# A change to a kernel

A Trainium2 kernel in Tile for eight cores. Each change is traced through the code before it is run; then its result is given, and at the end why.

## The inputs

From the reference program:

~~~python
D_MODEL = 2048
BATCH = 1
SEQ = 256
DEPTH = 1
CTX_LEN = 256
GRID_W = 64
Q_BLOCK = 128
ROPE_THETA = 10000.0
NORM_EPS = 1e-6
MLA_HEADS = 8
MLA_Q_LORA = 768
MLA_KV_LORA = 512
MLA_NOPE = 128
MLA_ROPE = 64
MLA_V = 128
GQA_HEADS = 8
GQA_KV_HEADS = 2
GQA_HEAD_DIM = 128
D_FF = 5632
CONV_W = 3
N_BRANCH = 2
KV_COLS = MLA_KV_LORA + MLA_ROPE + 2 * GQA_KV_HEADS * GQA_HEAD_DIM
Q_COLS = MLA_Q_LORA + GQA_HEADS * GQA_HEAD_DIM
GATE_COLS = N_BRANCH * D_MODEL
IN_COLS = KV_COLS + Q_COLS + GATE_COLS
KV_SPLITS = [MLA_KV_LORA, MLA_KV_LORA + MLA_ROPE, MLA_KV_LORA + MLA_ROPE + GQA_KV_HEADS * GQA_HEAD_DIM]
kernel_name = "hybrid_mla_gqa_convffn_dit_prefix"
_drawn_inputs = setup_float32
def setup_float32(seed: int = 0) -> dict:
    key = jax.random.key(0)
    ks = jax.random.split(key, 24)
    f32 = jnp.float32
    def nrm(k, shape, scale):
        return jax.random.normal(k, shape, f32) * scale
    def gain(k, shape):
        return 1.0 + 0.01 * jax.random.normal(k, shape, f32)
    L, D = DEPTH, D_MODEL
    return {
        "x": nrm(ks[0], (BATCH, SEQ, D), 1.0),
        "c": nrm(ks[1], (BATCH, D), 1.0),
        "ctx": nrm(ks[2], (BATCH, CTX_LEN, D), 1.0),
        "c_ctx": nrm(ks[3], (D,), 0.5),
        "w_ada": nrm(ks[4], (L, D, 6 * D), 0.5 * D ** -0.5),
        "b_ada": nrm(ks[5], (L, 6 * D), 0.01),
        "norm1_g": gain(ks[6], (L, D)),
        "w_in": nrm(ks[7], (L, D, IN_COLS), D ** -0.5),
        "mla_q_norm_g": gain(ks[8], (L, MLA_Q_LORA)),
        "w_q_up": nrm(ks[9], (L, MLA_Q_LORA, MLA_HEADS * (MLA_NOPE + MLA_ROPE)), MLA_Q_LORA ** -0.5),
        "mla_kv_norm_g": gain(ks[10], (L, MLA_KV_LORA)),
        "w_kv_up": nrm(ks[11], (L, MLA_KV_LORA, MLA_HEADS * (MLA_NOPE + MLA_V)), MLA_KV_LORA ** -0.5),
        "gqa_q_norm_g": gain(ks[12], (L, GQA_HEAD_DIM)),
        "gqa_k_norm_g": gain(ks[13], (L, GQA_HEAD_DIM)),
        "w_br_a": nrm(ks[14], (L, MLA_HEADS * MLA_V, D), (MLA_HEADS * MLA_V) ** -0.5),
        "w_br_b": nrm(ks[15], (L, GQA_HEADS * GQA_HEAD_DIM, D), (GQA_HEADS * GQA_HEAD_DIM) ** -0.5),
        "w_out": nrm(ks[16], (L, D, D), D ** -0.5),
        "norm2_g": gain(ks[17], (L, D)),
        "w_up": nrm(ks[18], (L, D, 2 * D_FF), D ** -0.5),
        "conv_w": nrm(ks[19], (L, CONV_W, 2 * D_FF), CONV_W ** -0.5),
        "conv_b": nrm(ks[20], (L, 2 * D_FF), 0.01),
        "w_down": nrm(ks[21], (L, D_FF, D), D_FF ** -0.5),
        "final_norm_g": gain(ks[22], (D,)),
    }
def setup_float32(seed=0):
    import zlib
    import numpy as np
    out = dict(_drawn_inputs(seed))
    spreads = {}
    factors = {'ctx': 4.397,
     'c_ctx': 3.467,
     'b_ada': 6.384,
     'norm1_g': 8.0,
     'mla_q_norm_g': 8.0,
     'w_q_up': 4.285,
     'mla_kv_norm_g': 8.0,
     'gqa_q_norm_g': 8.0,
     'gqa_k_norm_g': 8.0,
     'norm2_g': 8.0,
     'conv_b': 8.0,
     'final_norm_g': 5.664}
    for name, (base, spread) in spreads.items():
        noise = np.random.default_rng([zlib.crc32(name.encode()), seed]).standard_normal(out[name].shape)
        drawn = base * np.exp(spread * noise) if base else spread * noise
        out[name] = __import__('jax').numpy.asarray(drawn.astype(out[name].dtype))
    for name, factor in factors.items():
        out[name] = (out[name] * factor).astype(out[name].dtype)
    return out
def setup_inputs():
    return {k: jnp.asarray(v).astype(jnp.bfloat16) for k, v in setup_float32(0).items()}
~~~

## The kernel

This version passes the check below. Parts that the changes do not touch are left out, as marked.

~~~python
import numpy as np
import ml_dtypes
import concourse.bass as bass
import concourse.tile as tile
from concourse import mybir
F32 = mybir.dt.float32
BF = mybir.dt.bfloat16
H = mybir.dt.float16
I32 = mybir.dt.int32
ACT = mybir.ActivationFunctionType
ALU = mybir.AluOpType
AX = mybir.AxisListType
P = 128
EPS = 1e-6
RG = [list(range(8))]
# ... lines 16 to 30 left out
def _tables():
# ... lines 32 to 52 left out
    I = np.eye(128, dtype=np.float32)
# ... lines 54 to 57 left out
    rotk = np.zeros((128, 128), np.float32)
    rotk[:64, :64] = Ra.T
    rotk[:64, 64:] = Ra.T
    blk = np.kron(np.eye(32, dtype=np.float32), np.ones((4, 4), np.float32))
    c1 = np.concatenate([I, one, blk], 1)
    c2 = np.concatenate([Rb.T, dup, rotk, np.concatenate([Ca, Sa], 0), np.concatenate([Ca, Ca], 0),
                         np.concatenate([Sa, Sa], 0), Cb, Sb], 1)
    return c1.astype(np.float16), c2.astype(np.float16)
def kernel(tc, ins, outs):
# ... lines 67 to 69 left out
    c1d = nc.inline_tensor(c1np, name="const_a")
    c2d = nc.inline_tensor(c2np, name="const_b")
    sy, ve, sc, pe, gp = nc.sync, nc.vector, nc.scalar, nc.tensor, nc.gpsimd
# ... lines 73 to 81 stand in the diff
        def T(shape, dt, name, tag=None):
            return sb.tile(shape, dt, name=name, tag=tag or name)
        def mm_bank(name="mmb"):
            return ps.tile([P, 512], F32, name=name, tag="mm", bufs=6)
        def tr_bank(dt, n, name="trb"):
            return ps.tile([P, n], dt, name=name, tag="tr", bufs=2)
        G1 = T([P, 8224], H, "G1")
        G2 = T([P, 6240], H, "G2")
        G3 = T([P, 4160], H, "G3")
        g_ada1 = T([P, 8, 64], F32, "g_ada1")
        g_ada2 = T([P, 512], F32, "g_ada2")
        def blk(G, lo, n):
            return G[:, lo:lo + 8 * n].rearrange("p (r f) -> p r f", r=8)
        g_xn = [blk(G1, 4096 * i, 512) for i in range(2)]
        g_y = [blk(G1, 2048 * i, 256) for i in range(2)]
        g_f = [blk(G1, 4096 + 2064 * i, 258) for i in range(2)]
        g_u = blk(G2, 0, 520)
        g_c = blk(G2, 4160, 260)
# ... lines 100 to 106 stand in the diff
                                  reason="queue order")
        held = {"ctl": []}
        def load(dst, src, after=(), eng=None):
# ... lines 110 to 118 stand in the diff
        load(cc_[:, 1, :], ins["c_ctx"][:].rearrange("(p j) -> p j", j=2))
        wada_d = ins["w_ada"][0].rearrange("(p j) c -> p j c", j=2)
        adaw = []
        for ch in range(6):
            adaw.append(T([P, 2, 2048], BF, "adaw%d" % ch, tag=["A1", "A0", "A2", "A3", "big5", "wu0"][ch]) if ch < 2 else None)
        def load_ada(ch, after=()):
# ... lines 125 to 133 stand in the diff
        id32 = T([P, P], F32, "id32")
        blk32 = T([P, P], F32, "blk32")
        ve.tensor_copy(blk32[:], c1[:, 256:384])
        ve.tensor_copy(idb[:], ident)
        ve.tensor_copy(id32[:], ident)
        r_sp = sy.partition_id()
        win = ins["w_in"][0].rearrange("(j p) c -> p j c", p=P)
        wu = [T([P, 16, 256], BF, "wu0"), T([P, 16, 128], BF, "wu2"), T([P, 16, 128], BF, "wu3")]
# ... lines 142 to 146 left out
        r0 = 0
        voff = {}
        for n, k in (("norm1_g", 16), ("mla_kv_norm_g", 4), ("gqa_k_norm_g", 1), ("gqa_k_norm_g", 1), (None, 2),
                     ("mla_q_norm_g", 6), (None, 2)):
            if n is not None:
                load(v2[r0:r0 + k, :], ins[n][0].rearrange("(b p) -> b p", p=P))
                voff.setdefault(n, (0, r0))
# ... lines 154 to 160 stand in the diff
            kw = dict(rearrange="R p S f -> S p R f") if a2a else dict(repeat="R p f -> S p R f")
            if src.dtype == H:
                src, d32 = src.bitcast(F32), dst.bitcast(F32)
            else:
# ... lines 165 to 196 stand in the diff
            pxv = mm_bank("pxv")
            for b in range(4):
                pe.matmul(pxv[:, b * 128:(b + 1) * 128], xr[:, v, b * 128:(b + 1) * 128], dg[:, v, :], start=True, stop=True)
            px.append(pxv)
        for h in range(2):
            for v in range(2):
                o = xnt[:, h * 512:(h + 1) * 512].rearrange("p (q b v t) -> p v q b t", q=2, b=4, v=2)[:, v]
                i = px[v][:].rearrange("p (b t q) -> p q b t", b=4, q=4)[:, 2 * h:2 * h + 2]
                for q in range(2):
                    if v == 0:
                        ve.tensor_copy(o[:, q], i[:, q])
                    else:
# ... lines 209 to 217 stand in the diff
        cf = T([P, 2, 2], F32, "cf")
        ve.tensor_tensor(cf[:], cc_[:], ce[:].rearrange("p (v j) -> p v j", v=2), ALU.mult)
        ve.tensor_copy(sct[:, :, 0:2].rearrange("p j v -> p v j"), cf[:])
        ve.tensor_tensor(sct[:, :, 2:4].rearrange("p j v -> p v j"), cf[:], sct[:, :, 0:2].rearrange("p j v -> p v j"), ALU.subtract)
        pa = mm_bank("pa")
        for ch in (1, 0):
# ... lines 224 to 233 left out
        v1t = T([P, 96], F32, "v1t")
        pv = tr_bank(BF, 1024, "pv")
# ... lines 236 to 238 left out
        pv = tr_bank(BF, 1024, "pv")
# ... lines 240 to 242 left out
        def vcol(n, i=0, k=1):
            w, o = voff[n]
            return vt[w][:, o + i:o + i + k]
        ug = T([P, 3], F32, "ug")
        ve.tensor_copy(ug[:, 0:2], v2t[:, bass.ds(ve.snap((r_ve // 2) * 2 + voff["mla_kv_norm_g"][1]), 2)])
# ... lines 248 to 255 stand in the diff
            ve.tensor_tensor(am[:, v, 16:32], s1v[:, v, 0:16], v1t[:, 0:16], ALU.add)
            ve.tensor_tensor(am[:, v, 0:16], s1v[:, v, 16:32], v1t[:, 16:32], ALU.add)
            ve.scalar_tensor_tensor(am[:, v, 0:16], am[:, v, 0:16], 1.0, vcol("norm1_g", 0, 16), ALU.add, ALU.mult)
        z = T([P, 16, 512], H, "z")
# ... lines 260 to 268 left out
        half = pe.snap((r_pe % 2) * 256)
        lat6 = pe.snap(256 - (r_pe // 6) * (1 - r_pe // 7) * 256)
        def stats(pstile, dstbuf):
            sq = wk.tile([P, 256], H, name="sq", tag="sq")
            sc.activation(sq[:], pstile[:, 0:256], ACT.Square)
            pt = tr_bank(F32, 512, "pst")
# ... lines 275 to 360 stand in the diff
        tmp = wk.tile([P, 256], F32, name="ropet", tag="f32t", bufs=4)
# ... lines 362 to 457 stand in the diff
        pe.matmul(prk[:, 0:256], rotk, g_c[0:64, 7, 0:256], start=True, stop=True)
        kp = T([P, 512], H, "kp")
        sc.activation(kp[:, 0:256], pd[:, 0:256], ACT.Copy)
        t1 = wk.tile([P, 256], F32, name="ropet", tag="f32t", bufs=4)
        t2 = wk.tile([P, 256], F32, name="ropeu", tag="f32u")
# ... lines 463 to 480 stand in the diff
            for b in range(16):
# ... lines 482 to 543 stand in the diff
            po = mm_bank("pwo")
            for jj in range(2):
# ... lines 546 to 552 stand in the diff
            pt = tr_bank(F32, 512, "pts")
            for t in range(2):
# ... lines 555 to 560 stand in the diff
            for m in range(2):
                pe.transpose(pxn[:, t * 256 + m * 128:t * 256 + m * 128 + 128], x1[:, m, t * 128:(t + 1) * 128], id32[:])
        sc.activation(x1n, pxn[:].rearrange("p (t d) -> p t d", t=2), ACT.Copy)
        pfg = bcast_rows(vcol("fg", 0, 2), 2, "pfg")
        fgb = late[:, 2048:2304]
        sc.activation(fgb, pfg[:, 0:256], ACT.Copy)
        r2p = T([P, 2, 2], F32, "r2p")
        r2n = T([P, 2], F32, "r2n")
# ... lines 569 to 579 stand in the diff
            sc.activation(z2[:, j, :], zt[:], ACT.Identity, bias=sh2[:, j:j + 1])
        hT = T([P, 6, 256], H, "hT")
        abuf = {}
        def conv_tile(m, pu):
            t1 = wk.tile([P, 256], F32, name="cv", tag="f32t", bufs=4)
            o = t1[:]
            c = [vcol("cv%d" % k, m) for k in range(4)]
            sc.activation(o, pu[:, 0:256], ACT.Identity, bias=c[3], scale=c[1])
            ve.scalar_tensor_tensor(o[:, 1:256], pu[:, 0:255], c[0], o[:, 1:256], ALU.mult, ALU.add)
            ve.scalar_tensor_tensor(o[:, 0:255], pu[:, 1:256], c[2], o[:, 0:255], ALU.mult, ALU.add)
            if m <= 5:
                a = late[:, m * 256:m * 256 + 256]
                n = 128 if m < 5 else 64
                sc.activation(a[0:n, :], o[0:n, :], ACT.Tanh, scale=0.5)
# ... lines 594 to 604 stand in the diff
                pe.matmul(banks[m][:, 0:256], wup[j // 4][:, j % 4, m * 128:(m + 1) * 128], z2[:, j, :], start=j == 0, stop=j == 15)
        for m in range(6):
            conv_tile(m, banks[m])
        for m in range(6, 11):
            pu = mm_bank("pup")
            for j in range(16):
# ... lines 611 to 619 stand in the diff
        sc.activation(g2b, pg2[:, 0:256], ACT.Copy)
        syb = T([P, 2, 8, 256], H, "syb", tag="big5")
        ofb = T([P, 2, 2048], BF, "ofb", tag="wg1")
        ks = (0, 1, 2, 3, 5, 4)
        for tt in range(2):
            py = [mm_bank("py") for c in range(4)]
            for k in ks:
# ... lines 627 to 632 stand in the diff
                    ve.tensor_copy(dst, py[c][:])
                else:
                    sc.activation(dst, py[c][:], ACT.Copy)
            gather(g_y[tt], syb[:, tt], 13 + tt, a2a=True)
        sf = T([P, 2, 258], H, "sf")
        x2 = late[:, 3584:4096].rearrange("p (t d) -> p t d", t=2)
        for tt in range(2):
# ... lines 640 to 642 left out
            ve.tensor_tensor(x2[:, tt, :], pz[:, 0:256], g2b, ALU.mult)
            ve.tensor_tensor(x2[:, tt, :], x2[:, tt, :], x1n[:, tt, :], ALU.add)
            sq = wk.tile([P, 256], H, name="sq", tag="sq")
            sc.activation(sq[:], x2[:, tt, :], ACT.Square, accum_out=sf[:, tt, 256:258].bitcast(F32))
            ve.tensor_tensor(sf[:, tt, 0:256], x2[:, tt, :], fgb, ALU.mult)
            gather(g_f[tt], sf[:, tt, :], 15 + tt)
# ... lines 649 to 655 stand in the diff
~~~

## The check

Each version is built for the chip and then run in the instruction-level simulator with its race detector on. The run must end, and the outputs must be finite and agree with the reference within bounds. A version can fail by a data race, a semaphore race, a deadlock, NaN or inf, wrong values, a read of memory that it has not written, or a refusal by the build. The simulator fills memory that was never written with NaN and refuses most reads of bytes that still belong to an earlier tile. Tile gives a tile its slot at its first write; tiles of one tag take their slots in the order in which the code first writes them, while other ready work may be reordered; a deadlock over slots is found when the kernel is built.

## Change 1, to the kernel above

~~~diff
--- before.py
+++ after.py
@@ -73,9 +73,10 @@
     r_sc = sc.partition_id()
     r_pe = pe.partition_id()
     r_ve = ve.partition_id()
+    r_gp = gp.partition_id()
     from contextlib import ExitStack
     with ExitStack() as es:
-        es.enter_context(tc.manual_schedule(engines={mybir.EngineType.SP}))
+        es.enter_context(tc.manual_schedule(engines={mybir.EngineType.SP, mybir.EngineType.PE, mybir.EngineType.Activation}))
         sb = es.enter_context(tc.tile_pool(name="sb", bufs=1))
         ps = es.enter_context(tc.tile_pool(name="ps", bufs=1, space=bass.MemoryType.PSUM))
         wk = es.enter_context(tc.tile_pool(name="wk", bufs=2))
@@ -100,7 +101,7 @@
         g_m = [blk(G2, 2048 * i, 256) for i in range(2)]
         g_o = [blk(G3, 2048 * i, 256) for i in range(2)]
         g_x1 = [blk(G3, 2080 * i, 260) for i in range(2)]
-        g_a2, g_a5 = blk(g_ada2, 0, 48), blk(g_ada2, 384, 16)
+        g_a2, g_a5, g_ag = blk(g_ada2, 0, 16), blk(g_ada2, 128, 32), blk(g_ada2, 384, 16)
         def dep(ins_, after):
             for a in after:
                 tc.add_manual_dep(ins_.ins, a.ins.name, mybir.DependencyInfo(mybir.DependencyClass.Sync, mybir.DependencyReason.DATA),
@@ -110,9 +111,11 @@
             i = (eng or sy).dma_start(out=dst, in_=src)
             dep(i, list(after))
             return i
+        c1 = T([P, 384], H, "c1")
+        load(c1[:], c1d[:], eng=sc)
         xr = T([P, 2, 512], BF, "xr")
         load(xr[:, 0, :], ins["x"][0, bass.ds(r_sc * 32, 32), :].rearrange("t (q f) -> (t q) f", q=4), eng=sc)
-        sc.preload_act_table_set("exp_and_others")
+        sc.preload_act_table_set("natural_log_exp_and_others")
         load(xr[:, 1, :], ins["ctx"][0].rearrange("t (q f) -> (t q) f", q=4))
         cc_ = T([P, 2, 2], BF, "cc")
         load(cc_[:, 0, :], ins["c"][0].rearrange("(p j) -> p j", j=2))
@@ -125,9 +128,7 @@
             if ch >= 2:
                 adaw[ch] = T([P, 2, 2048], BF, "adaw%d" % ch, tag=["A1", "A0", "A2", "A3", "big5", "wu0"][ch])
             return load(adaw[ch][:], wada_d[:, :, ch * 2048:(ch + 1) * 2048], after)
-        c1 = T([P, 384], H, "c1")
         load_ada(1)
-        load(c1[:], c1d[:])
         load_ada(0)
         ident, ones = c1[:, 0:128], c1[:, 128:256]
         idb = T([P, P], BF, "idb")
@@ -154,7 +155,7 @@
             r0 += k
         assert r0 == 32
         es.enter_context(nc.allow_low_precision(reason="fp16 activations"))
-        cm = tc.collective(replica_groups=RG, sems=17, shared_outs=[G1[:], G2[:], G3[:], g_ada1[:], g_ada2[:]])
+        cm = tc.collective(replica_groups=RG, sems=18, shared_outs=[G1[:], G2[:], G3[:], g_ada1[:], g_ada2[:]])
         cc = es.enter_context(cm)
         sems = list(cc.sems)
         def gather(dst, src, i, a2a=False):
@@ -165,32 +166,31 @@
                 d32 = dst
             inc = cc.remote_dma_broadcast_einops(d32, src, remote_sem=sems[i], **kw)
             cc.wait_inc(sems[i], inc, acquire=[dst])
-        def rsqrt(dst, src, scale, n, post=1.0):
-            x = wk.tile([P, 4], F32, name="rsx", tag="rsx")
-            h = wk.tile([P, 4], F32, name="rsh", tag="rsh")
-            y = wk.tile([P, 4], F32, name="rsy", tag="rsy")
-            xs, hs, ys = x[:, 0:n], h[:, 0:n], y[:, 0:n]
-            ve.tensor_scalar(xs, src, scale, EPS, ALU.mult, ALU.add)
-            ve.tensor_scalar(ys.bitcast(I32), xs.bitcast(I32), 1, None, ALU.logical_shift_right)
-            ve.tensor_scalar(ys.bitcast(I32), ys.bitcast(I32), -1.0, float(0x5F3759DF), ALU.mult, ALU.add)
-            ve.tensor_scalar_mul(xs, xs, -0.5)
-            for it in range(3):
-                ve.tensor_tensor(hs, ys, ys, ALU.mult)
-                ve.tensor_tensor(hs, hs, xs, ALU.mult)
-                ve.scalar_tensor_tensor(dst if it == 2 and post == 1.0 else ys, hs, 1.5, ys, ALU.add, ALU.mult)
-            if post != 1.0:
-                ve.tensor_scalar_mul(dst, ys, post)
+        epst = T([P, 3], F32, "epst")
+        for i, f in enumerate((1.0, 128.0, 192.0)):
+            ve.memset(epst[:, i:i + 1], EPS * f)
+        def rsqrt(dst, src, scale, kind=0):
+            f = (1.0, 128.0, 192.0)[kind]
+            sc.activation(dst, src, ACT.Ln, bias=epst[:, kind:kind + 1], scale=scale * f)
+            sc.activation(dst, dst, ACT.Exp, scale=-0.5)
+        def warm(n, rhs=None):
+            pw = ps.tile([P, 512], F32, name="pw", tag="tr", bufs=2)
+            for _ in range(n):
+                pe.matmul(pw[:, 0:256], ident, c1[:, 0:256] if rhs is None else rhs, start=True, stop=True)
         ss = T([P, 2], F32, "ss")
         dg = T([P, 2, 128], H, "dg")
         xnt = T([P, 1024], H, "xnt", tag="rbc")
         rs = T([P, 2], F32, "rs")
         px = []
-        for v in (1, 0):
+        ce = T([P, 4], F32, "ce")
+        ccf = cc_[:].rearrange("p v j -> p (v j)")
+        sc.activation(ce[:], ccf, ACT.Exp, scale=-1.0)
+        for v in (0, 1):
             sq = wk.tile([P, 512], H, name="sqx", tag="pp")
             sc.activation(sq[:], xr[:, v, :], ACT.Square, accum_out=ss[:, v:v + 1])
         pss_ = tr_bank(F32, 512, "pss_")
         pe.matmul(pss_[:, 0:2], blk32[:], ss[:], start=True, stop=True)
-        rsqrt(rs[:], pss_[:, 0:2], 1.0 / 2048, 2)
+        rsqrt(rs[:], pss_[:, 0:2], 1.0 / 2048)
         for v in range(2):
             ve.tensor_scalar_mul(dg[:, v, :], ident, rs[:, v:v + 1])
         for v in range(2):
@@ -209,9 +209,6 @@
                         sc.activation(o[:, q], i[:, q], ACT.Copy)
             if h == 0:
                 gather(g_xn[0], xnt[:, 0:512], 0)
-        ce = T([P, 4], F32, "ce")
-        ccf = cc_[:].rearrange("p v j -> p (v j)")
-        sc.activation(ce[:], ccf, ACT.Exp, scale=-1.0)
         ve.tensor_scalar_add(ce[:], ce[:], 1.0)
         ve.reciprocal(ce[:], ce[:])
         sct = T([P, 2, 4], BF, "sct")
@@ -248,8 +245,13 @@
         ve.tensor_copy(ug[:, 2:3], v2t[:, bass.ds(ve.snap(r_ve + voff["mla_q_norm_g"][1]), 1)])
         s1 = T([P, 64], F32, "s1")
         got1 = ve.tensor_reduce(s1[:], g_ada1[:].rearrange("p r c -> p c r"), AX.X, ALU.add)
-        for u, c0 in ((1, (1 - r_sp // 6) * (r_sp * 128 + 576) + 512), (2, r_sp * 128 + 1856)):
-            load(wu[u][:], win[:, :, bass.ds(c0, 128)], after=[got1])
+        load(wu[1][:], win[:, :, bass.ds((1 - r_sp // 6) * (r_sp * 128 + 576) + 512, 128)], after=[got1])
+        c2 = T([P, 1664], H, "c2")
+        load(c2[:], c2d[:])
+        rotg, dupk, rotk = c2[:, 0:128], c2[0:64, 128:256], c2[0:64, 256:384]
+        tq, kC, kS, gC, gS = [c2[:, 384 + 256 * i:640 + 256 * i] for i in range(5)]
+        load(wu[2][:], win[:, :, bass.ds(r_sp * 128 + 1856, 128)])
+        warm(22)
         am = T([P, 2, 32], F32, "am")
         s1v = s1[:].rearrange("p (b v) -> p v b", v=2)
         for v in range(2):
@@ -275,86 +277,64 @@
             for t in range(2):
                 pe.matmul(pt[:, t:t + 1], sq[:, t * 128:(t + 1) * 128], ones[:, 0:1], start=True, stop=True)
             return ve.tensor_copy(dstbuf, pt[:, 0:2])
+        vq = T([1, P], BF, "vq")
+        load(vq[:], ins["gqa_q_norm_g"][0].rearrange("(b p) -> b p", p=P))
+        pvq = tr_bank(BF, 1024, "pvq")
+        pe.transpose(pvq[:, 0:1], vq[:], idb[0:1, 0:1])
+        vqt = T([P, 1], F32, "vqt")
+        ve.tensor_copy(vqt[:], pvq[:, 0:1])
         su = T([P, 520], H, "su01")
         pus = [mm_bank("pu") for _ in range(2)]
         for j in range(16):
             for i in range(2):
                 pe.matmul(pus[i][:, 0:256], wu[0][:, j, i * 128:(i + 1) * 128], z[:, j, bass.ds(half, 256)], start=j == 0, stop=j == 15)
-        for i in range(2):
-            ve.tensor_scalar_mul(su[:, i * 256:(i + 1) * 256], pus[i][:, 0:256], ug[:, i:i + 1])
-            stats(pus[i], su[:, 512 + 4 * i:516 + 4 * i].bitcast(F32))
-        gather(g_u, su[:], 3)
         pc = mm_bank("pc")
         for j in range(16):
             pe.matmul(pc[:, 0:256], wu[1][:, j, :], z[:, j, bass.ds(lat6, 256)], start=j == 0, stop=j == 15)
+        for i in range(2):
+            done_u = ve.tensor_scalar_mul(su[:, i * 256:(i + 1) * 256], pus[i][:, 0:256], ug[:, i:i + 1])
+            stats(pus[i], su[:, 512 + 4 * i:516 + 4 * i].bitcast(F32))
+        gather(g_u, su[:], 3)
+        pq = mm_bank("pq")
+        for j in range(16):
+            pe.matmul(pq[:, 0:256], wu[2][:, j, :], z[:, j, 256:512], start=j == 0, stop=j == 15)
         suc = T([P, 260], H, "suc")
         done_c = ve.tensor_scalar_mul(suc[:, 0:256], pc[:, 0:256], ug[:, 2:3])
         stats(pc, suc[:, 256:260].bitcast(F32))
         gather(g_c, suc[:], 4)
-        c2 = T([P, 1664], H, "c2")
-        load(c2[:], c2d[:], after=[done_c])
-        rotg, dupk, rotk = c2[:, 0:128], c2[0:64, 128:256], c2[0:64, 256:384]
-        tq, kC, kS, gC, gS = [c2[:, 384 + 256 * i:640 + 256 * i] for i in range(5)]
         wkv = T([P, 4, 256], BF, "wkv")
-        load(wkv[:], ins["w_kv_up"][0].rearrange("(j p) c -> p j c", p=P))
+        load(wkv[:], ins["w_kv_up"][0].rearrange("(j p) c -> p j c", p=P), after=[done_u])
         wq = T([P, 6, 192], BF, "wq")
-        prev = [load(wq[:], ins["w_q_up"][0].rearrange("(j p) c -> p j c", p=P))]
+        prev = [load(wq[:], ins["w_q_up"][0].rearrange("(j p) c -> p j c", p=P), after=[done_c])]
+        wg = [None, None]
+        for b in (1, 0):
+            wg[b] = T([P, 16, 256], BF, "wg%d" % b)
+            prev.append(load(wg[b][:], win[:, :, bass.ds(r_sp * 256 + 2880 + 2048 * b, 256)], after=prev[-2:-1]))
         vl = T([63, P], BF, "vl")
         ve.memset(vl[:], 0.0)
         def vload(name, rows, src, r):
             load(vl[r:r + rows, :], src)
-            if name:
-                voff[name] = (1, r)
-        a0 = r_sp * 704
-        for k in range(4):
-            src = ins["conv_w"][0, k] if k < 3 else ins["conv_b"][0]
-            voff["cv%d" % k] = (1, 11 * k)
-        wg = []
-        for b in range(2):
-            t = T([P, 16, 256], BF, "wg%d" % b)
-            prev.append(load(t[:], win[:, :, bass.ds(r_sp * 256 + 2880 + 2048 * b, 256)], after=prev[-2:-1]))
-            wg.append(t)
-        vload("norm2_g", 16, ins["norm2_g"][0].rearrange("(b p) -> b p", p=P), 45)
-        vload("fg", 2, ins["final_norm_g"][:].rearrange("(b p) -> b p", p=P), 61)
+            voff[name] = (1, r)
         wbr = [None, None]
         for b, n in ((1, "w_br_b"), (0, "w_br_a")):
             wbr[b] = T([P, 8, 256], BF, "wbr%d" % b)
             prev.append(load(wbr[b][:], ins[n][0].rearrange("(j p) c -> p j c", p=P), after=prev[-2:-1]))
-        prev.append(load_ada(2, after=prev[-2:-1]))
-        for k in range(4):
-            src = ins["conv_w"][0, k] if k < 3 else ins["conv_b"][0]
-            r0 = 11 * k
-            load(vl[r0:r0 + 5, :], src[bass.ds(a0, 640)].rearrange("(b p) -> b p", p=P))
-            load(vl[r0 + 5:r0 + 6, 0:64], src[bass.ds(a0 + 640, 64)].rearrange("(b p) -> b p", p=64))
-            load(vl[r0 + 5:r0 + 6, 64:128], src[bass.ds(a0 + 5632 + 640, 64)].rearrange("(b p) -> b p", p=64))
-            load(vl[r0 + 6:r0 + 11, :], src[bass.ds(a0 + 5632, 640)].rearrange("(b p) -> b p", p=P))
-        for ch in (3, 4):
-            prev.append(load_ada(ch, after=prev[-2:-1]))
         wo = T([P, 16, 256], BF, "wo", tag="wu0")
         prev.append(load(wo[:], ins["w_out"][0].rearrange("(j p) c -> p j c", p=P), after=prev[-2:-1]))
         xd = T([P, 2, 256], BF, "xd")
         load(xd[:], ins["x"][0].rearrange("(t p) d -> p t d", p=P)[:, :, bass.ds(r_sp * 256, 256)])
-        wqr = T([P, 6, 128], BF, "wqr")
-        ve.tensor_copy(wqr[:, :, 0:64], wq[:, :, 128:192])
-        for a in range(2):
-            ve.tensor_scalar_mul(wqr[:, :, 64 + a * 32:80 + a * 32], wq[:, :, 128 + a * 32 + 16:128 + a * 32 + 32], -1.0)
-            ve.tensor_copy(wqr[:, :, 80 + a * 32:96 + a * 32], wq[:, :, 128 + a * 32:128 + a * 32 + 16])
+        prev.append(load_ada(2, after=prev[-2:-1]))
+        prev.append(load_ada(3, after=prev[-2:-1]))
+        vload("norm2_g", 16, ins["norm2_g"][0].rearrange("(b p) -> b p", p=P), 45)
+        vload("fg", 2, ins["final_norm_g"][:].rearrange("(b p) -> b p", p=P), 61)
+        prev.append(load_ada(4, after=prev[-2:-1]))
         vlt = T([P, 63], F32, "vlt")
         vt[1] = vlt
-        pq = mm_bank("pq")
-        for j in range(16):
-            pe.matmul(pq[:, 0:256], wu[2][:, j, :], z[:, j, 256:512], start=j == 0, stop=j == 15)
         qbs = T([P, 2], F32, "qbs")
         stats(pq, qbs[:])
-        vq = T([1, P], BF, "vq")
-        load(vq[:], ins["gqa_q_norm_g"][0].rearrange("(b p) -> b p", p=P), eng=sc)
-        pvq = tr_bank(BF, 1024, "pvq")
-        pe.transpose(pvq[:, 0:1], vq[:], idb[0:1, 0:1])
-        vqt = T([P, 1], F32, "vqt")
-        ve.tensor_copy(vqt[:], pvq[:, 0:1])
         qg = T([P, 256], H, "qg")
         ve.tensor_scalar_mul(qg[:], pq[:, 0:256], vqt[:])
-        rsqrt(qbs[:], qbs[:], 1.0 / 128, 2, 128.0 ** -0.5)
+        rsqrt(qbs[:], qbs[:], 1.0 / 128, 1)
         pr = mm_bank("pr")
         pe.matmul(pr[:, 0:256], rotg, qg[:], start=True, stop=True)
         qbr = T([P, 256], H, "qbr")
@@ -362,96 +342,93 @@
         ve.tensor_tensor(tmp[:], pr[:, 0:256], gS, ALU.mult)
         ve.tensor_tensor(qbr[:], qg[:], gC, ALU.mult)
         ve.tensor_tensor(qbr[:], qbr[:], tmp[:], ALU.add)
+        warm(16)
         def bcast_rows(col, n, name):
             pb = mm_bank(name)
             for t in range(n):
                 pe.matmul(pb[:, t * 128:(t + 1) * 128], col[:, t:t + 1].to_broadcast([P, P]), id32[:], start=True, stop=True)
             return pb
-        def attend(parts, rscale, vtl, osl, nm):
-            pT = T([P, 4, 256], H, "pT" + nm)
+        so = T([P, 2, 256], H, "so")
+        kvh = ve.snap((r_ve // 4) * 256)
+        kvs = ve.snap((r_ve // 4) * 4 + 512)
+        kvg = gp.snap((r_gp // 4) * 256)
+        kvp = pe.snap((r_pe // 4) * 256)
+        gst = g_u[:, :, 512:520].bitcast(F32)
+        rk = T([P, 4], F32, "rk")
+        ve.tensor_copy(rk[:].rearrange("p (h t) -> p h t", h=2), g_u[:, 4:6, bass.ds(kvs, 4)].bitcast(F32))
+        rkv = T([P, 4], F32, "rkv")
+        t8 = T([P, 2, 4], F32, "t8")
+        ve.tensor_tensor(t8[:], gst[:, 0:2], gst[:, 2:4], ALU.add)
+        ve.tensor_tensor(rkv[:].rearrange("p (h t) -> p h t", h=2), t8[:, :, 0:2], t8[:, :, 2:4], ALU.add)
+        pbg = bcast_rows(rk, 4, "pbg")
+        rkb = T([P, 512], F32, "rkb")
+        rsqrt(rkb[:], pbg[:], 1.0 / 128)
+        prg = mm_bank("prg")
+        pe.matmul(prg[:, 0:256], rotg, g_u[:, 5, bass.ds(kvp, 256)], start=True, stop=True)
+        kg = T([P, 2, 256], H, "kg")
+        t1 = wk.tile([P, 256], F32, name="ropet", tag="f32t", bufs=4)
+        t2 = wk.tile([P, 256], F32, name="ropeu", tag="f32u")
+        gp.tensor_copy(kg[:, 0, :], g_u[:, 4, bass.ds(kvg, 256)])
+        ve.tensor_tensor(t2[:], g_u[:, 5, bass.ds(kvh, 256)], gC, ALU.mult)
+        ve.tensor_tensor(t1[:], prg[:, 0:256], gS, ALU.mult)
+        ve.tensor_tensor(kg[:, 1, :], t1[:], t2[:], ALU.add)
+        vraw = T([P, 2, 256], H, "vraw")
+        gp.tensor_copy(vraw[:], g_u[:, 6:8, bass.ds(kvg, 256)])
+        def ckv(i, h=None):
+            s = g_u[:, 2 * (i // 2):2 * (i // 2) + 2, (i % 2) * 256:(i % 2) * 256 + 256]
+            return s if h is None else s[:, h]
+        pbk = bcast_rows(rkv, 4, "pbk")
+        rkvb = T([P, 512], F32, "rkvb", tag="rbc")
+        rsqrt(rkvb[:], pbk[:], 1.0 / 512)
+        rsqrt(rkv[:], rkv[:], 1.0 / 512)
+        pk = mm_bank("pk")
+        for i in range(4):
+            pe.matmul(pk[:].rearrange("p (h t) -> p h t", h=2), wkv[:, i, 0:128], ckv(i), start=i == 0, stop=i == 3)
+        def scores(parts):
+            res = []
             for qt in range(2):
                 pss = mm_bank("pss")
                 for n, (qq, kk) in enumerate(parts):
                     pe.matmul(pss[:], qq[:, qt * 128:(qt + 1) * 128], kk, start=n == 0, stop=n == len(parts) - 1)
-                mx = wk.tile([P, 1], F32, name="mx", tag="mx" + nm)
-                ve.tensor_reduce(mx[:], pss[:], AX.X, ALU.max)
-                ve.scalar_tensor_tensor(mx[:], mx[:], -1.0, rscale[:, qt:qt + 1], ALU.mult, ALU.mult)
-                pp = wk.tile([P, 512], H, name="pp", tag="pp" if nm == "a" else "ppb")
-                sm = wk.tile([P, 1], F32, name="sm", tag="sm" + nm)
-                sc.activation(pp[:], pss[:], ACT.Exp, bias=mx[:], scale=rscale[:, qt:qt + 1], accum_out=sm[:])
-                ve.reciprocal(sm[:], sm[:])
-                ve.tensor_scalar_mul(pp[:], pp[:], sm[:])
-                pt = tr_bank(H, 1024, "ppt")
-                for kt in range(4):
-                    pe.transpose(pt[:, kt * 128:(kt + 1) * 128], pp[:, kt * 128:(kt + 1) * 128], ident)
-                ve.tensor_copy(pT[:, :, qt * 128:(qt + 1) * 128], pt[:, 0:512].rearrange("p (k q) -> p k q", k=4))
+                res.append(pss)
+            return res
+        def soft(pss, rscale, qt, nm, cols=None):
+            mx = wk.tile([P, 1], F32, name="mx", tag="mx" + nm)
+            src = pss[:]
+            if cols is None:
+                ve.tensor_reduce(mx[:], src, AX.X, ALU.max)
+            else:
+                ve.tensor_tensor_reduce(src, src, cols, 1.0, -3.0e38, ALU.mult, ALU.max, mx[:])
+            ve.scalar_tensor_tensor(mx[:], mx[:], -1.0, rscale[:, qt:qt + 1], ALU.mult, ALU.mult)
+            pp = wk.tile([P, 512], H, name="pp", tag="pp" if nm == "a" else "ppb")
+            sm = wk.tile([P, 1], F32, name="sm", tag="sm" + nm)
+            sc.activation(pp[:], src, ACT.Exp, bias=mx[:], scale=rscale[:, qt:qt + 1], accum_out=sm[:])
+            ve.reciprocal(sm[:], sm[:])
+            di = wk.tile([P, 128], H, name="di", tag="di" + nm)
+            ve.tensor_scalar_mul(di[:], ident, sm[:])
+            return pp, di
+        def turn(pT, ppd, qt, on_act):
+            pp, di = ppd
+            pt = mm_bank("ppt")
+            for kt in range(4):
+                pe.matmul(pt[:, kt * 128:(kt + 1) * 128], pp[:, kt * 128:(kt + 1) * 128], di[:], start=True, stop=True)
+            o, i = pT[:, :, qt * 128:(qt + 1) * 128], pt[:].rearrange("p (k q) -> p k q", k=4)
+            if on_act:
+                sc.activation(o, i, ACT.Copy)
+            else:
+                ve.tensor_copy(o, i)
+        def av(vtl, pT, osl):
             po = mm_bank("po")
             for kt in range(4):
                 pe.matmul(po[:, 0:256], vtl[:, kt, :], pT[:, kt, :], start=kt == 0, stop=kt == 3)
-            return sc.activation(osl, po[:, 0:256], ACT.Copy)
-        so = T([P, 2, 256], H, "so")
-        kvh = ve.snap((r_ve // 4) * 256)
-        kvs = ve.snap((r_ve // 4) * 4 + 512)
-        rk = T([P, 4], F32, "rk")
-        ve.tensor_copy(rk[:].rearrange("p (h t) -> p h t", h=2), g_u[:, 4:6, bass.ds(kvs, 4)].bitcast(F32))
-        rsqrt(rk[:], rk[:], 1.0 / 128, 4)
-        vraw = T([P, 2, 256], H, "vraw")
-        ve.tensor_copy(vraw[:], g_u[:, 6:8, bass.ds(kvh, 256)])
-        pbg = bcast_rows(rk, 4, "pbg")
-        rkb = T([P, 512], F32, "rkb")
-        sc.activation(rkb[:], pbg[:], ACT.Copy)
-        kg = T([P, 2, 256], H, "kg")
-        ve.tensor_tensor(kg[:], g_u[:, 4:6, bass.ds(kvh, 256)], rkb[:].rearrange("p (h t) -> p h t", h=2), ALU.mult)
-        prg = mm_bank("prg")
-        pe.matmul(prg[:, 0:256], rotg, kg[:, 1, :], start=True, stop=True)
-        t1 = wk.tile([P, 256], F32, name="ropet", tag="f32t", bufs=4)
-        t2 = wk.tile([P, 256], F32, name="ropeu", tag="f32u")
-        ve.tensor_tensor(t1[:], prg[:, 0:256], gS, ALU.mult)
-        ve.tensor_tensor(t2[:], kg[:, 1, :], gC, ALU.mult)
-        ve.tensor_tensor(kg[:, 1, :], t1[:], t2[:], ALU.add)
-        pvt = tr_bank(H, 1024, "pvt")
-        for t in range(4):
-            pe.transpose(pvt[:, t * 128:(t + 1) * 128], vraw[:, t // 2, (t % 2) * 128:(t % 2) * 128 + 128], ident)
-        vb = T([P, 4, 128], H, "vb")
-        ve.tensor_copy(vb[:], pvt[:, 0:512].rearrange("p (k q) -> p k q", k=4))
-        attend([(qbr, kg[:].rearrange("p h t -> p (h t)"))], qbs, vb, so[:, 1, :], "b")
-        gather(g_o[1], so[:, 1, :], 5)
-        rkv = T([P, 4], F32, "rkv")
-        t8 = T([P, 2, 4], F32, "t8")
-        gst = g_u[:, :, 512:520].bitcast(F32)
-        ve.tensor_tensor(t8[:], gst[:, 0:2], gst[:, 2:4], ALU.add)
-        ve.tensor_tensor(rkv[:].rearrange("p (h t) -> p h t", h=2), t8[:, :, 0:2], t8[:, :, 2:4], ALU.add)
-        rsqrt(rkv[:], rkv[:], 1.0 / 512, 4)
+            return ve.tensor_copy(osl, po[:, 0:256])
+        sb_ = scores([(qbr, kg[:].rearrange("p h t -> p (h t)"))])
+        pd0 = [soft(sb_[qt], qbs, qt, "b", rkb[:]) for qt in range(2)]
+        kn = T([P, 512], H, "kn")
+        ve.tensor_tensor(kn[:], pk[:], rkvb[:], ALU.mult)
         rq = T([P, 2], F32, "rq")
         ve.tensor_reduce(rq[:], g_c[:, 0:6, 256:260].bitcast(F32).rearrange("p i t -> p t i"), AX.X, ALU.add)
-        rsqrt(rq[:], rq[:], 1.0 / 768, 2, 192.0 ** -0.5)
-        def ckv(i, h=None):
-            s = g_u[:, 2 * (i // 2):2 * (i // 2) + 2, (i % 2) * 256:(i % 2) * 256 + 256]
-            return s if h is None else s[:, h]
-        pk = mm_bank("pk")
-        for i in range(4):
-            pe.matmul(pk[:].rearrange("p (h t) -> p h t", h=2), wkv[:, i, 0:128], ckv(i), start=i == 0, stop=i == 3)
-        pbk = bcast_rows(rkv, 4, "pbk")
-        rkvb = T([P, 512], F32, "rkvb", tag="rbc")
-        sc.activation(rkvb[:], pbk[:], ACT.Copy)
-        kn = T([P, 512], H, "kn")
-        ve.tensor_tensor(kn[:], pk[:], rkvb[:], ALU.mult)
-        va = T([P, 4, 128], H, "va")
-        pvv = mm_bank("pvv")
-        for t in range(4):
-            for i in range(4):
-                pe.matmul(pvv[:, t * 128:(t + 1) * 128], ckv(i, t // 2)[:, (t % 2) * 128:(t % 2) * 128 + 128], wkv[:, i, 128:256], start=i == 0, stop=i == 3)
-        ve.tensor_tensor(va[:], pvv[:].rearrange("p (t d) -> p t d", t=4), rkv[:].unsqueeze(2).to_broadcast([P, 4, 128]), ALU.mult)
-        pqn = mm_bank("pqn")
-        for i in range(6):
-            pe.matmul(pqn[:, 0:256], wq[:, i, 0:128], g_c[:, i, 0:256], start=i == 0, stop=i == 5)
-        qn = T([P, 256], H, "qn")
-        sc.activation(qn[:], pqn[:, 0:256], ACT.Copy)
-        pqr = mm_bank("pqr")
-        for i in range(6):
-            pe.matmul(pqr[:, 0:256], wqr[:, i, :], g_c[:, i, 0:256], start=i == 0, stop=i == 5)
-        qp = T([P, 256], H, "qp")
-        ve.tensor_tensor(qp[:], pqr[:, 0:256], tq, ALU.mult)
+        rsqrt(rq[:], rq[:], 1.0 / 768, 2)
         pd = mm_bank("pd")
         pe.matmul(pd[:].rearrange("p (h t) -> p h t", h=2), dupk, g_c[0:64, 6:8, 0:256], start=True, stop=True)
         prk = mm_bank("prk")
@@ -463,18 +440,88 @@
         ve.tensor_tensor(t1[:], prk[:, 0:256], kS, ALU.mult)
         ve.tensor_tensor(t2[:], pd[:, 256:512], kC, ALU.mult)
         ve.tensor_tensor(kp[:, 256:512], t1[:], t2[:], ALU.add)
-        done_o = attend([(qn, kn[:]), (qp, kp[:])], rq, va, so[:, 0, :], "a")
+        wqr = T([P, 6, 128], BF, "wqr")
+        gp.tensor_copy(wqr[:, :, 0:64], wq[:, :, 128:192])
+        for a in range(2):
+            gp.tensor_scalar_mul(wqr[:, :, 64 + a * 32:80 + a * 32], wq[:, :, 128 + a * 32 + 16:128 + a * 32 + 32], -1.0)
+            gp.tensor_copy(wqr[:, :, 80 + a * 32:96 + a * 32], wq[:, :, 128 + a * 32:128 + a * 32 + 16])
+        pqn = mm_bank("pqn")
+        for i in range(6):
+            pe.matmul(pqn[:, 0:256], wq[:, i, 0:128], g_c[:, i, 0:256], start=i == 0, stop=i == 5)
+        qn = T([P, 256], H, "qn")
+        sc.activation(qn[:], pqn[:, 0:256], ACT.Copy)
+        pqr = mm_bank("pqr")
+        for i in range(6):
+            pe.matmul(pqr[:, 0:256], wqr[:, i, :], g_c[:, i, 0:256], start=i == 0, stop=i == 5)
+        qp = T([P, 256], H, "qp")
+        ve.tensor_tensor(qp[:], pqr[:, 0:256], tq, ALU.mult)
+        pvt = tr_bank(H, 1024, "pvt")
+        for t in range(4):
+            pe.transpose(pvt[:, t * 128:(t + 1) * 128], vraw[:, t // 2, (t % 2) * 128:(t % 2) * 128 + 128], ident)
+        vb = T([P, 4, 128], H, "vb")
+        sc.activation(vb[:], pvt[:, 0:512].rearrange("p (k q) -> p k q", k=4), ACT.Copy)
+        pTb = T([P, 4, 256], H, "pTb")
+        turn(pTb, pd0[0], 0, True)
+        turn(pTb, pd0[1], 1, True)
+        sa_ = scores([(qn, kn[:]), (qp, kp[:])])
+        av(vb, pTb, so[:, 1, :])
+        gather(g_o[1], so[:, 1, :], 5)
+        pd1 = [soft(sa_[qt], rq, qt, "a") for qt in range(2)]
+        pvv = mm_bank("pvv")
+        for t in range(4):
+            for i in range(4):
+                pe.matmul(pvv[:, t * 128:(t + 1) * 128], ckv(i, t // 2)[:, (t % 2) * 128:(t % 2) * 128 + 128], wkv[:, i, 128:256], start=i == 0, stop=i == 3)
+        va = T([P, 4, 128], H, "va")
+        ve.tensor_tensor(va[:], pvv[:].rearrange("p (t d) -> p t d", t=4), rkv[:].unsqueeze(2).to_broadcast([P, 4, 128]), ALU.mult)
+        gates = T([P, 2, 2, 256], H, "gates")
+        pgs = {}
+        def gate_mm(b, m):
+            pg = mm_bank("pg")
+            for j in range(16):
+                pe.matmul(pg[:, 0:256], wg[b][:, j, m * 128:(m + 1) * 128], z[:, j, 256:512], start=j == 0, stop=j == 15)
+            pgs[b, m] = pg
+        def gate_act(b, m):
+            sc.activation(gates[:, b, m, :], pgs[b, m][:, 0:256], ACT.Tanh, scale=0.5)
+        gate_mm(1, 0)
+        pTa = T([P, 4, 256], H, "pTa")
+        turn(pTa, pd1[0], 0, True)
+        turn(pTa, pd1[1], 1, True)
+        av(va, pTa, so[:, 0, :])
         gather(g_o[0], so[:, 0, :], 6)
-        gates = T([P, 2, 2, 256], H, "gates")
-        for b in range(2):
-            for m in range(2):
-                pg = mm_bank("pg")
-                for j in range(16):
-                    pe.matmul(pg[:, 0:256], wg[b][:, j, m * 128:(m + 1) * 128], z[:, j, 256:512], start=j == 0, stop=j == 15)
-                sc.activation(gates[:, b, m, :], pg[:, 0:256], ACT.Tanh, scale=0.5)
-        pv = tr_bank(BF, 1024, "pvl")
-        pe.transpose(pv[:, 0:63], vl[:], idb[0:63, 0:63])
-        ve.tensor_copy(vlt[:], pv[:, 0:63])
+        sc.preload_act_table_set("exp_and_others")
+        gate_act(1, 0)
+        gate_mm(1, 1)
+        gate_act(1, 1)
+        sm_ = T([P, 2, 256], H, "smrg")
+        tbs = []
+        def br(b, m):
+            pb = mm_bank("pbr")
+            for h in range(8):
+                pe.matmul(pb[:, 0:256], wbr[b][:, h, m * 128:(m + 1) * 128], g_o[b][:, h, :], start=h == 0, stop=h == 7)
+            return pb
+        for m in range(2):
+            pb = br(1, m)
+            tb = wk.tile([P, 256], F32, name="tb", tag="f32u")
+            ve.scalar_tensor_tensor(tb[:], gates[:, 1, m, :], 1.0, pb[:, 0:256], ALU.add, ALU.mult)
+            tbs.append(tb)
+        for m in range(2):
+            gate_mm(0, m)
+            gate_act(0, m)
+        sc.preload_act_table_set("natural_log_exp_and_others")
+        done_m = []
+        for m in range(2):
+            pb = br(0, m)
+            ta = wk.tile([P, 256], F32, name="ta", tag="f32t", bufs=4)
+            ve.scalar_tensor_tensor(ta[:], gates[:, 0, m, :], 1.0, pb[:, 0:256], ALU.add, ALU.mult)
+            done_m.append(ve.tensor_tensor(sm_[:, m, :], ta[:], tbs[m][:], ALU.add))
+            gather(g_m[m], sm_[:, m, :], 9 + m)
+        late = T([P, 4096], F32, "late", tag="z")
+        xT = late[:, 3072:3584].rearrange("p (m t) -> p m t", m=2)
+        pxt = tr_bank(BF, 1024, "pxt")
+        for m in range(2):
+            for t in range(2):
+                pe.transpose(pxt[:, m * 256 + t * 128:m * 256 + t * 128 + 128], xd[:, t, m * 128:(m + 1) * 128], idb[:])
+        ve.tensor_copy(xT, pxt[:, 0:512].rearrange("p (m t) -> p m t", m=2))
         ada2 = T([P, 64], F32, "ada2")
         def ada_chunk(ch):
             pa2 = tr_bank(F32, 512, "pa2")
@@ -482,62 +529,40 @@
                 for jj in range(2):
                     pe.matmul(pa2[:, b:b + 1], adaw[ch][:, jj, b * 128:(b + 1) * 128], sct[:, jj, 0:1], start=jj == 0, stop=jj == 1)
             return ve.tensor_copy(ada2[:, (ch - 2) * 16:(ch - 1) * 16], pa2[:, 0:16])
-        for ch in (2, 3, 4):
-            ada_chunk(ch)
-        gather(g_a2, ada2[:, 0:48], 7)
         m2 = T([P, 64], F32, "m2")
-        ve.tensor_reduce(m2[:, 0:48], g_a2.rearrange("p r c -> p c r"), AX.X, ALU.add)
-        ve.tensor_tensor(m2[:, 0:48], m2[:, 0:48], v1t[:, 32:80], ALU.add)
         a2 = T([P, 16], F32, "a2")
-        ve.scalar_tensor_tensor(a2[:], m2[:, 32:48], 1.0, vcol("norm2_g", 0, 16), ALU.add, ALU.mult)
         sh2 = m2[:, 16:32]
         g12 = T([P, 2, 2], F32, "g12")
         r2 = ve.snap(r_ve * 2)
+        def ada_sum(lo, hi, g):
+            ve.tensor_reduce(m2[:, lo:hi], g.rearrange("p r c -> p c r"), AX.X, ALU.add)
+            ve.tensor_tensor(m2[:, lo:hi], m2[:, lo:hi], v1t[:, 32 + lo:32 + hi], ALU.add)
+        ada_chunk(2)
+        gather(g_a2, ada2[:, 0:16], 7)
+        ada_sum(0, 16, g_a2)
         ve.tensor_scalar_mul(g12[:, 0, :], m2[:, 0:16][:, bass.ds(r2, 2)], 0.5)
-        late = T([P, 4096], F32, "late", tag="z")
-        xT = late[:, 3072:3584].rearrange("p (m t) -> p m t", m=2)
-        pxt = tr_bank(BF, 1024, "pxt")
-        for m in range(2):
-            for t in range(2):
-                pe.transpose(pxt[:, m * 256 + t * 128:m * 256 + t * 128 + 128], xd[:, t, m * 128:(m + 1) * 128], idb[:])
-        ve.tensor_copy(xT, pxt[:, 0:512].rearrange("p (m t) -> p m t", m=2))
-        sm_ = T([P, 2, 256], H, "smrg")
-        pbs = [[None, None], [None, None]]
-        for b in (1, 0):
-            for m in range(2):
-                pb = mm_bank("pbr")
-                for h in range(8):
-                    pe.matmul(pb[:, 0:256], wbr[b][:, h, m * 128:(m + 1) * 128], g_o[b][:, h, :], start=h == 0, stop=h == 7)
-                pbs[m][b] = pb
-                if b == 0:
-                    ta = wk.tile([P, 256], F32, name="ta", tag="f32t", bufs=4)
-                    ve.scalar_tensor_tensor(ta[:], gates[:, 0, m, :], 1.0, pb[:, 0:256], ALU.add, ALU.mult)
-                    done_m = ve.tensor_tensor(sm_[:, m, :], ta[:], tbs[m][:], ALU.add)
-                    gather(g_m[m], sm_[:, m, :], 9 + m)
-                else:
-                    if m == 0:
-                        tbs = []
-                    tb = wk.tile([P, 256], F32, name="tb", tag="f32u")
-                    ve.scalar_tensor_tensor(tb[:], gates[:, 1, m, :], 1.0, pb[:, 0:256], ALU.add, ALU.mult)
-                    tbs.append(tb)
+        a0 = r_sp * 704
+        for k in range(4):
+            src = ins["conv_w"][0, k] if k < 3 else ins["conv_b"][0]
+            voff["cv%d" % k] = (1, 11 * k)
+            r0 = 11 * k
+            load(vl[r0:r0 + 5, :], src[bass.ds(a0, 640)].rearrange("(b p) -> b p", p=P))
+            load(vl[r0 + 5:r0 + 6, 0:64], src[bass.ds(a0 + 640, 64)].rearrange("(b p) -> b p", p=64))
+            load(vl[r0 + 5:r0 + 6, 64:128], src[bass.ds(a0 + 5632 + 640, 64)].rearrange("(b p) -> b p", p=64))
+            load(vl[r0 + 6:r0 + 11, :], src[bass.ds(a0 + 5632, 640)].rearrange("(b p) -> b p", p=P))
         wup = []
         wupd = ins["w_up"][0].rearrange("(j p) c -> p j c", p=P)
-        last = [done_m]
-        for q in range(4):
+        def load_up(q, after):
             t = T([P, 4, 1408], BF, "wup%d" % q, tag="A%d" % q)
             js = slice(4 * q, 4 * q + 4)
-            l1 = load(t[:, :, 0:704], wupd[:, js, bass.ds(r_sp * 704, 704)], after=last)
+            l1 = load(t[:, :, 0:704], wupd[:, js, bass.ds(r_sp * 704, 704)], after=after)
             load(t[:, :, 704:768], wupd[:, js, bass.ds(r_sp * 704 + 5632 + 640, 64)])
-            l2 = load(t[:, :, 768:1408], wupd[:, js, bass.ds(r_sp * 704 + 5632, 640)], after=last)
-            last = [l1]
+            l2 = load(t[:, :, 768:1408], wupd[:, js, bass.ds(r_sp * 704 + 5632, 640)])
             wup.append(t)
-        load_ada(5, after=[l2])
-        wdn = []
-        wd01 = T([P, 2, 2048], BF, "wdn01", tag="wu0")
-        wdt = [wd01[:, 0], wd01[:, 1]] + [T([P, 2048], BF, "wdn%d" % k, tag=["wu2", "wu3", "wbr0", "wbr1"][k - 2])[:] for k in range(2, 6)]
-        for k in (2, 3, 4, 5, 0, 1):
-            n = 128 if k < 5 else 64
-            load(wdt[k][0:n, :], ins["w_down"][0, k * 128:k * 128 + n, :])
+            return l1, l2
+        l1, _ = load_up(0, prev[-1:])
+        l1, l2 = load_up(1, [l1, done_m[1]])
+        warm(16)
         x1 = late[:, 2560:3072].rearrange("p (m t) -> p m t", m=2)
         sx = T([P, 2, 260], H, "sx1")
         for m in range(2):
@@ -546,7 +571,7 @@
                 for R in range(8):
                     pe.matmul(po[:, 0:256], wo[:, 2 * R + jj, m * 128:(m + 1) * 128], g_m[jj][:, R, :],
                               start=R + jj == 0, stop=R == 7 and jj == 1)
-            ve.scalar_tensor_tensor(x1[:, m, :], po[:, 0:256], g12[:, 0, m:m + 1], xT[:, m, :], ALU.mult, ALU.add)
+            done_x = ve.scalar_tensor_tensor(x1[:, m, :], po[:, 0:256], g12[:, 0, m:m + 1], xT[:, m, :], ALU.mult, ALU.add)
             sq = wk.tile([P, 256], H, name="sq", tag="sq")
             sc.activation(sq[:], x1[:, m, :], ACT.Square)
             ve.tensor_copy(sx[:, m, 0:256], x1[:, m, :])
@@ -555,6 +580,23 @@
                 pe.matmul(pt[:, t:t + 1], sq[:, t * 128:(t + 1) * 128], ones[:, 0:1], start=True, stop=True)
             ve.tensor_copy(sx[:, m, 256:260].bitcast(F32), pt[:, 0:2])
             gather(g_x1[m], sx[:, m, :], 11 + m)
+        ada_chunk(3)
+        ada_chunk(4)
+        gather(g_a5, ada2[:, 16:48], 8)
+        ada_sum(16, 48, g_a5)
+        load_up(2, [l1, done_x])
+        _, l2 = load_up(3, [l2])
+        load_ada(5)
+        wdn = []
+        wd01 = T([P, 2, 2048], BF, "wdn01", tag="wu0")
+        wdt = [wd01[:, 0], wd01[:, 1]] + [T([P, 2048], BF, "wdn%d" % k, tag=["wu2", "wu3", "wbr0", "wbr1"][k - 2])[:] for k in range(2, 6)]
+        for k in (2, 3, 4, 5, 0, 1):
+            n = 128 if k < 5 else 64
+            load(wdt[k][0:n, :], ins["w_down"][0, k * 128:k * 128 + n, :])
+        pv = tr_bank(BF, 1024, "pvl")
+        pe.transpose(pv[:, 0:63], vl[:], idb[0:63, 0:63])
+        ve.tensor_copy(vlt[:], pv[:, 0:63])
+        ve.scalar_tensor_tensor(a2[:], m2[:, 32:48], 1.0, vcol("norm2_g", 0, 16), ALU.add, ALU.mult)
         x1n = late[:, 1536:2048].rearrange("p (t d) -> p t d", t=2)
         pxn = mm_bank("pxn")
         for t in range(2):
@@ -569,11 +611,13 @@
         for m in range(2):
             ve.tensor_reduce(r2p[:, m, :], g_x1[m][:, :, 256:260].bitcast(F32).rearrange("p i t -> p t i"), AX.X, ALU.add)
         ve.tensor_tensor(r2n[:], r2p[:, 0, :], r2p[:, 1, :], ALU.add)
-        rsqrt(r2n[:], r2n[:], 1.0 / 2048, 2)
+        rsqrt(r2n[:], r2n[:], 1.0 / 2048)
+        warm(20)
         pb2 = bcast_rows(r2n, 2, "pb2")
         r2b = T([P, 256], F32, "r2b")
         ve.tensor_copy(r2b[:], pb2[:, 0:256])
         z2 = T([P, 16, 256], H, "z2", tag="wg0")
+        warm(6)
         for j in range(16):
             zt = wk.tile([P, 256], F32, name="zt", tag="f32t", bufs=4)
             ve.scalar_tensor_tensor(zt[:], g_x1[j % 2][:, j // 2, 0:256], a2[:, j:j + 1], r2b[:], ALU.mult, ALU.mult)
@@ -594,11 +638,12 @@
                 ve.scalar_tensor_tensor(a[0:n, :], a[0:n, :], 1.0, o[0:n, :], ALU.add, ALU.mult)
                 abuf[m] = a
                 if m == 5:
-                    b = wk.tile([64, 256], F32, name="cvb", tag="cvb")
+                    b = wk.tile([64, 256], F32, name="cvb", tag="cvb", bufs=1)
                     sc.activation(b[:], o[64:128, :], ACT.Copy)
                     ve.tensor_tensor(hT[0:64, 5, :], a[0:64, :], b[:], ALU.mult)
             else:
                 ve.tensor_tensor(hT[:, m - 6, :], abuf[m - 6], o, ALU.mult)
+        sc.preload_act_table_set("exp_and_others")
         banks = {m: mm_bank("pup") for m in range(6)}
         for j in range(16):
             for m in range(6):
@@ -611,9 +656,8 @@
                 pe.matmul(pu[:, 0:256], wup[j // 4][:, j % 4, m * 128:(m + 1) * 128], z2[:, j, :], start=j == 0, stop=j == 15)
             conv_tile(m, pu)
         ada_chunk(5)
-        gather(g_a5, ada2[:, 48:64], 8)
-        ve.tensor_reduce(m2[:, 48:64], g_a5.rearrange("p r c -> p c r"), AX.X, ALU.add)
-        ve.tensor_tensor(m2[:, 48:64], m2[:, 48:64], v1t[:, 80:96], ALU.add)
+        gather(g_ag, ada2[:, 48:64], 17)
+        ada_sum(48, 64, g_ag)
         ve.tensor_scalar_mul(g12[:, 1, :], m2[:, 48:64][:, bass.ds(r2, 2)], 0.5)
         pg2 = bcast_rows(g12[:, 1, :], 2, "pg2")
         g2b = late[:, 2304:2560]
@@ -627,6 +671,8 @@
                 n = 128 if k < 5 else 64
                 for c in range(4):
                     pe.matmul(py[c][:], hT[0:n, k, tt * 128:(tt + 1) * 128], wdt[k][0:n, c * 512:(c + 1) * 512], start=k == ks[0], stop=k == ks[-1])
+            if tt == 1:
+                sc.preload_act_table_set("natural_log_exp_and_others")
             for c in range(4):
                 dst = syb[:, tt, 2 * c:2 * c + 2, :].rearrange("p s f -> p (s f)")
                 if c % 2:
@@ -649,7 +695,7 @@
         for tt in range(2):
             rf = wk.tile([P, 1], F32, name="rf", tag="rf")
             ve.tensor_reduce(rf[:], g_f[tt][:, :, 256:258].bitcast(F32).rearrange("p i t -> p t i"), AX.X, ALU.add)
-            rsqrt(rf[:], rf[:], 1.0 / 2048, 1)
+            rsqrt(rf[:], rf[:], 1.0 / 2048)
             of = ofb[:, tt].rearrange("p (r d) -> p r d", r=8)
             ve.tensor_scalar_mul(of, g_f[tt][:, :, 0:256], rf[:])
             sy.dma_start(out=out[0, tt * 128:(tt + 1) * 128, :], in_=ofb[:, tt])
~~~

### Trace

**Step 1. Hunks in the diff's order.**
- `r_gp`; PE and Activation join SP in `manual_schedule`.
- `g_ada2` is cut into `g_a2` (16 per rank), `g_a5` (32) and `g_ag` (16).
- `c1` loads first, on the ACT queue; the first table preload becomes the log/exp set.
- 17 semaphores become 18.
- `rsqrt` becomes Ln then Exp on ScalarE, with bias `epst`; `warm` adds throwaway matmuls in tag `tr`; `ce` moves up.
- `c2`, `wu[2]`, `vq` load earlier; `pc` and `pq` matmuls are hoisted; `wkv`, `wq`, `wg`, `wo`, the ada chunks and `vl` loads are reordered.
- `attend` splits into `scores`, `soft`, `turn`, `av`; K normalisation moves from `kg` to the scores; some copies go to GpSimd.
- `a2` is computed after the `vl` transpose; `cvb` gets `bufs=1`; table preloads are added.

**Step 2. Receive ranges and semaphores.** Could the three pieces of `g_ada2` overlap? `blk(G, lo, n)` covers lo to lo+8n: 0–128, 128–384 and 384–512, exactly 512 columns. Sources are `ada2[:, 0:16]`, `[:, 16:48]`, `[:, 48:64]`, with widths 16, 32, 16. Indices are 7, 8 and 17; the others printed are 0, 3–6 and 9–16. 17 needs `sems=18`, which is given. `ada_sum` reads `v1t` 32:48, 48:80 and 80:96, matching the old 32:80 and 80:96.

**Step 3. Rsqrt arithmetic.** Kind 1: f = 128, scale 1/128·128 = 1, bias 128·EPS, so the result is (s+128·EPS)^-0.5, equal to the old (s/128+EPS)^-0.5·128^-0.5. Kind 2 with 1/768: scale 192/768, bias 192·EPS, again the old `post`. Kind 0 is plain. `epst` columns 0, 1, 2 are memset before the first call. In-place `rsqrt(rkv[:], rkv[:], ...)` follows `pbk`, whose matmuls need raw `rkv`; that WAR is on a tile that Tile tracks. ScalarE may read `pbg` from PSUM and write SBUF. Inputs are sums of squares plus a positive bias, so Ln stays finite.

**Step 4. Activation tables.** Tanh appears in `gate_act` and `conv_tile`; each run follows `preload_act_table_set("exp_and_others")`, which the Trainium skill's page on ScalarE lists with tanh. Ln appears after the return to the natural-log set: the `r2n` rsqrt precedes the conv preload, and the final `rf` rsqrt follows the preload at `tt == 1`. ACT order is now the written order, so no function drifts across a preload.

**Step 5. Deferred K norm.** Old: `kg` scaled per key, then rotated. Rotation mixes only partitions of one token, so a per-key scale commutes. `soft` with `cols` multiplies `pss` by `rkb` in place and takes the max, then Exp reads the scaled `src`. Key order: `rk` is (h t) over ranks 4 and 5, broadcast to columns t·128; `kg` is (h, 256), so 512 keys agree. Legal operands? One tensor input is PSUM, the other SBUF, output fp32 in PSUM; this meets the PSUM page's limit of one PSUM tensor input for VectorE. Range: `kg` has the magnitude of the fp16 `g_u` it came from.

**Step 6. The new turn.** `pe.matmul(pt[...], pp[...], di[:])` gives pp.T @ diag(1/sum): keys by queries, each query column scaled. Each kt writes its own 128 columns with `start=True, stop=True`, four disjoint slices of one bank with nothing accumulating. The fp32 tile of 512 columns is one bank. `pp` is at most 1 and `di` is about 1/512 or more, both safe in fp16.

**Step 7. GpSimd and register operands.** `gp.tensor_copy(kg[:, 0, :], ...)`, `vraw` and `wqr` touch only SBUF. Each engine uses its own snapped offset: `kvg` on gp, `kvh` on ve, `kvp` on pe. `kg[:, 1, :]` comes from VectorE, so all of `kg` has a writer. `wqr` columns 0:64 plus 64:80, 80:96, 96:112, 112:128 are all filled; no Pool instruction reads what another wrote.

**Step 8. PE order against PSUM slots.** Numbering `mm` tiles from pus0=0: pus1=1, pc=2, pq=3, pr=4, pbg=5, prg=6, pbk=7, pk=8, pssb0=9, pssb1=10, pd=11, prk=12, pqn=13, pqr=14, ppt=15 and 16, pssa=17 and 18, po=19, pvv=20, pg=21. Every release is written earlier. Later, six `pup` banks follow the reads of `pxn`, `pfg`, `pb2`. Second-half `py` takes two free slots and two evacuated ones. In `tr`, `pw` has only writers, so its release waits on PE alone.

**Step 9. SP order against slots and added waits.** Is any wait circular? `vq` issues before `wkv`, which waits `done_u`; PE transposes `vq` before the `pus` matmuls, so the order is consistent. `wo` (tag wu0) waits the `pus` matmuls. `load_up(1)` waits `done_m[1]`, whose wbr and wg inputs are issued earlier. `load_up(2)` waits `done_x`, needing `wo`, `adaw` 2 and `xd`, all earlier. `wup2` and `wup3` need `ada_chunk(2)` and `(3)`, whose weights are loaded. `load_ada(5)` follows the last `wo` use. `wd01` waits `ada_chunk(5)`, but it is the last pair of loads and that chunk needs `adaw` 5, already issued.

**Step 10. Tile reuse elsewhere.** `f32u` has two slots: t2 of kg, t2 of kp, tb0, tb1; both earlier ones are dead by then. `late` shares tag `z`; its first write, `xT`, stands after all four `gate_mm`. `rkvb` reuses `xnt`'s slot, long read. `cvb` is used once.

**Step 11. Remote overwrites.** `g_m` (G2 0–4096) covers `g_u`. Could a peer still read `g_u`, since gp now does? Sending `sm_` needs both `tbs` and `ta`, so every peer's `g_o[1]` and `g_o[0]`. The first depends on `kg`, `vraw`, `rkb`; the second on `pk`, `pvv`, `rkv`. Thus every `g_u` reader is done. `g_x1` over `g_o` needs both `g_m` halves, and `g_m[1]` leaves after the last `br`.

**Step 12. Names before reads.** `vlt` is now written before `a2` reads `vcol("norm2_g")`, the `vl` loads precede that transpose on SP, and `voff` for the conv rows is set before `conv_tile`. Lines 260–268 and 640–642 are unseen.

**Step 13. Forecast.** No fault was found. The riskiest new access is GpSimd's read of `g_u` beneath `g_m`, closed by `done_m.append(ve.tensor_tensor(sm_[:, m, :], ta[:], tbs[m][:], ALU.add))`. The remaining doubt is a deadlock from the newly fixed PE and ACT orders. The version is expected to pass.

Verdict before the run: it passes the check (chance of passing: 80 in 100).

### Result

The version passed the check.

## Why change 1 passed

A near version deadlocked:

~~~text
concourse.bass_interp.DeadlockException: Deadlock detected!
Tile sxs_558 (needed by I-564, InstCustomDveAnt from kernel.py::402) is waiting for a slot of tag 'big5' of pool 'sb' (bufs=1); all of that tag's slots are held by adaw4_479.
If the tiles on a line above must be live at the same time, raise bufs= for their tag or give some of them another tag.
Core 0, ins I-565, InstTensorScalarPtr from kernel.py::404 deadlocked waiting for instruction I-564, InstCustomDveAnt from kernel.py::402 to complete in instruction I-565
Core 0, ins I-568, InstActivation from kernel.py::407 deadlocked waiting for instruction I-565, InstTensorScalarPtr from kernel.py::404 to complete in instruction I-568
[cut]
~~~

From that version to this one (the hunks that bear on the fault; one other is left out):

~~~diff
--- before.py
+++ after.py
@@ -399,7 +399,5 @@
                 ve.tensor_reduce(mx[:], src, AX.X, ALU.max)
             else:
-                sx_ = sxs[:, qt]
-                ve.tensor_tensor_reduce(sx_, src, cols, 1.0, -3.0e38, ALU.mult, ALU.max, mx[:])
-                src = sx_
+                ve.tensor_tensor_reduce(src, src, cols, 1.0, -3.0e38, ALU.mult, ALU.max, mx[:])
             ve.scalar_tensor_tensor(mx[:], mx[:], -1.0, rscale[:, qt:qt + 1], ALU.mult, ALU.mult)
             pp = wk.tile([P, 512], H, name="pp", tag="pp" if nm == "a" else "ppb")
~~~

The place where the near version broke was the single slot of tag `big5`. `prev.append(load_ada(4, after=prev[-2:-1]))` is written before the attention code, and chunk 4's tag in the list is `"big5"`, so `adaw4` takes the slot. Its readers are the matmuls of `ada_chunk(4)`, now written after the `x1` loop. PE follows the written order under `manual_schedule`, so those matmuls come after the attention matmuls.

The near version put `sxs` in `big5` and wrote it in `soft`. Its message says that `sxs_558`, needed by I-564 (`InstCustomDveAnt`, the only call on the differing lines, `tensor_tensor_reduce`), waits for a slot held by `adaw4_479`. I-565 and I-568 wait behind it; counted from the hunk header, lines 404 and 407 are the `mx` scaling and the `Exp`. The rest is cut, but the code that the shown hunk leaves unchanged closes the cycle: `turn` on PE needs `pp` from that `Exp`, and `ada_chunk(4)` comes later on PE.

This version writes `ve.tensor_tensor_reduce(src, src, cols, ...)` back into the score bank and needs no `big5` tile. The next printed `big5` tile is `syb`, first written after `ada_chunk(4)`. The check states that tiles of one tag are first written in the code's order, and the message shows the holder keeping the slot; so in a one-slot tag a later tile must not be needed by work that the holder's last read is held behind.

On a chip. No chip run of this version is shown, and a pass in the simulator leaves that open.

The trace in hindsight. The pass was forecast without the deciding check. One item of step 1 is false: `wu[2]` does not load earlier, since its load followed that of `wu[1]` directly and now stands behind that of `c2`. Step 11's "covers" is loose, because `g_u` runs to column 4160 and `g_m` ends at 4096. Neither slip bears on the verdict. Step 5 found the in-place write `ve.tensor_tensor_reduce(src, src, cols, ...)` legal but did not say what it avoids. Step 9 walked `wu0` and the `wup` tags, and step 10 other reused tags; neither followed `big5` from `adaw4` to `syb`. Recounted: semaphore indices 7, 8 and 17 fit 18; `g_ada2` pieces end at 128, 384 and 512; `mm` tiles 0 to 21 are in order; the two `di` tags take 1024 bytes.

Step 13 named the GpSimd read of `g_u` as riskiest, while the near run broke on a slot. The pass settles its doubt about the PE and ACT orders, for the simulator only. Step 12 named unseen lines without resting on them.

To carry over. When a matmul stream is held in written order and a scratch tile is put in a one-slot tag, list every tile of that tag in first-write order and check that the holder's last reader is not written behind work that needs the new tile.
